# A change to a kernel

A Trainium2 kernel in raw Bass. Each change is traced through the code before it is run; then its result is given, and at the end why.

## The inputs

From the reference program:

~~~python
D_MODEL = 1024
BATCH = 1
SEQ = 256
DEPTH = 1
D_CONV = D_MODEL
CONV_WIDTH = 3
N_HEADS = 16
HEAD_DIM = 64
D_ATTN = N_HEADS * HEAD_DIM
ATTN_PATTERNS = ((128, 1), (512, 4), (2048, 16))
QB = 128
IN_COLS = 4 * D_CONV + 4 * D_ATTN + 2 * D_MODEL
EPS = 1e-6
DEPTH_2 = 2
N_MEM = 256
MAIN_W = 3 * D_MODEL // 4
N_HEADS_2 = MAIN_W // HEAD_DIM
MEM_HEADS = 4
MEM_W = D_MODEL - MAIN_W
MEM_HEAD_DIM = MEM_W // MEM_HEADS
MIX_W = MAIN_W + MEM_W
NSA_KV_HEADS = 1
NSA_KV_W = NSA_KV_HEADS * HEAD_DIM
CMP_LEN = 32
CMP_STRIDE = 16
CMP_HIDDEN = 4 * HEAD_DIM
SLC_BLOCK = 64
SLC_TOPK = 16
WINDOW = 512
NSA_Q_CHUNK = 64
FORCE_SCORE = 1.0e4
MOBA_BLOCK = 256
MOBA_TOPK = 3
MOBA_Q_CHUNK = 8
REL_BUCKETS = 32
REL_MAX_DIST = 128
D_FF = 2816
CONV_W = 3
N_A = DEPTH_2 // 2
N_B = DEPTH_2 - N_A
ALPHA = (2.0 * DEPTH_2) ** 0.25
BETA = (8.0 * DEPTH_2) ** -0.25
LN_EPS = 1e-5
NEG_INF = -1e30
TINY = 1e-30
A_IN = sum(A_IN_SIZES)
B_IN_SIZES = (MAIN_W, MEM_W)
B_IN = sum(B_IN_SIZES)
def setup_inputs(seed=0):
    out = dict(first_inputs(seed))
    for name, value in second_inputs(seed + 1).items():
        if name != "x":
            out[name + "_2"] = value
    return out
def setup_inputs(seed=0):
    import zlib
    import numpy as np
    out = dict(_drawn_inputs(seed))
    spreads = {}
    factors = {'norm_g': 3.77,
     'b_merge': 8.0,
     'final_g': 2.834,
     'a_cmp_pe_k_2': 8.0,
     'a_cmp_w1_k_2': 3.04,
     'a_cmp_w2_k_2': 3.168,
     'a_cmp_pe_v_2': 5.93,
     'a_w_mem_kv_2': 2.859,
     'b_w_mem_kv_2': 2.878,
     'ffn_conv_b_2': 8.0}
    for name, (base, spread) in spreads.items():
        noise = np.random.default_rng([zlib.crc32(name.encode()), seed]).standard_normal(out[name].shape)
        drawn = base * np.exp(spread * noise) if base else spread * noise
        out[name] = jnp.asarray(drawn.astype(out[name].dtype))
    for name, factor in factors.items():
        out[name] = (out[name] * factor).astype(out[name].dtype)
    return out
~~~

## The kernel

This version passes the check below. Parts that the changes do not touch are left out, as marked.

~~~python
from contextlib import ExitStack
import numpy as np
import concourse.bass as bass
from concourse import mybir
F32 = mybir.dt.float32
F32R = mybir.dt.float32r
BF16 = mybir.dt.bfloat16
ALU = mybir.AluOpType
ACT = mybir.ActivationFunctionType
AX = mybir.AxisListType
P = 128
T = 256
NT = T // P
D = 1024
KT = D // P
DH = 64
PAIRS1 = 8
PAIRS2 = 6
NCMP = 15
CMP_STRIDE, CMP_LEN = 16, 32
CMP = 16
FT = 2816 // P
EPS_RMS, EPS_LN = 1e-6, 1e-5
ALPHA = 4.0 ** 0.25
# ... lines 25 to 29 left out
CAUSAL = P + T
RING = 3
PER1 = 9
B_FIRST = KT
B_MIX = B_FIRST + PAIRS1 * PER1
B_KM0 = B_MIX + 3 * KT
# ... lines 36 to 39 left out
B_KM = B_ROWS0 + KT
B_FFN0 = B_KM + 2
B_VM = B_FFN0 + 3 * FT
B_MOBA = B_VM + 2
B_QK = B_MOBA + PAIRS2
B_ROWS1 = B_QK + 2 * PAIRS2 + 2
B_FFN1 = B_ROWS1 + KT
N_BLOCKS = B_FFN1 + 3 * FT
# ... lines 48 to 50 left out
FETCHED = {nm: (0, 1, 2, 3, 4, 5) if nm in ("n0", "n3") else (4, 5, 0, 1, 2, 3)
           for nm in ("n0", "n1", "n2", "n3", "n4")}
WARM_SETUP = 12
WARM_START = 5
SPLIT = 192
WARM_PAIR = 6
WARM_SCORES = 4
def cmp_block(n):
# ... lines 59 to 68 stand in the diff
    m = (b - B_DEEP) % DEEP
    return RING + m if m < RING else (B_DEEP + m) % RING
def loads_of(b):
    if b < B_DEEP:
        return b // RING + 1
    earlier = len(range(home_of(b), B_DEEP, RING)) if home_of(b) < RING else 0
    return earlier + (b - B_DEEP) // DEEP + 1
def loads_per(b, blocks):
    return blocks // (RING if b < B_DEEP else DEEP)
class Chain:
    def __init__(self, engine, sem, per=0):
        self.engine, self.sem, self.per, self.n, self.i = engine, sem, per, 0, 0
    def begin(self, i):
        self.i, self.n = i, 0
    def link(self, instruction):
        self.n += 1
        instruction.then_inc(self.sem, 1)
        self.engine.wait_ge(self.sem, self.i * self.per + self.n if self.per else self.n)
    def end(self):
        assert self.n == self.per, self.n
def build_program(nc, a):
    ctx = ExitStack()
    with ctx:
# ... lines 92 to 99 left out
        raw = [sb(f"raw{n}", [P, KT, P]) for n in range(RING)]
        wh = [sb(f"wh{n}", [P, KT, P], F32R) for n in range(RING)]
        wl = [sb(f"wl{n}", [P, KT, P], F32R) for n in range(RING)]
# ... lines 103 to 110 left out
        mixh = sb("mixh", [P, 2, KT, T], F32R)
        mixl = sb("mixl", [P, 2, KT, T], F32R)
        gates = sb("gates", [P, 2, KT, T])
# ... lines 114 to 150 left out
        t_dg = sb("t_dg", [P, 4, T])
        t_d, t_e, t_f, t_g = [t_dg[:, n, :] for n in range(4)]
# ... lines 153 to 156 left out
        convf = sb("convf", [P, 2, FT, 4])
        half = sb("half", [P, 1])
        xf = pt[:, :, :, :].rearrange("p b a (s t) -> p (b a s) t", s=2)
        blk = pt[:, 0, 0, :].rearrange("p (s l n) -> p s l n", s=2, l=16)
        onehot = sc[0:33, 0, 0, :]
# ... lines 162 to 168 stand in the diff
        sq = pr[:, 0, :, :].rearrange("p h c -> p (h c)")
        landed = [sem(f"landed{n}") for n in range(DEEP)]
        split_h, split_l, used = sem("split_h"), sem("split_l"), sem("used")
# ... lines 172 to 179 left out
        S = {}
# ... lines 181 to 194 left out
        def norm_wait(engine, nm, what, count):
            before = norms.index(nm) - first_norm.get(what, 0)
            engine.wait_ge(S[nm, what], before * per_norm[what] + count)
        for ph in ("p1", "p3", "p5", "pm3", "pm5"):
            for what in ("s", "max", "exp", "prob", "turned", "pt_act", "pt_dve", "o", "oh", "ol"):
                S[ph, what] = sem(f"{ph}_{what}")
        for ph in ("p1", "p3", "p5"):
# ... lines 202 to 205 left out
        for ph in ("p2", "f0", "f1"):
# ... lines 207 to 217 left out
        def _(sp):
# ... lines 219 to 221 left out
            for t in range(NT):
                sp.dma_start(x_tok[:, t, :], a["x"][0, t * P:(t + 1) * P, :]).then_inc(x_in[t], 16)
            sp.dma_start(gbt[:, :, :], a["gains_t"]).then_inc(gains_in, 16)
            for b in range(RING):
                load(b, slot_of(b))
            sp.dma_start(convw[:, :, :], a["conv_t"]).then_inc(consts_in, 16)
            sp.dma_start(bm[:, :, :], a["b_merge_t"]).then_inc(consts_in, 16)
            sp.dma_start(onehot[:, :], a["distance_hot"]).then_inc(consts_in, 16)
            sp.dma_start(relb[0:32, :], a["rel_bias_2"]).then_inc(consts_in, 16)
            sp.dma_start(convf[:, :, :, :], a["conv_f_t"]).then_inc(consts_in, 16)
            sp.dma_start(pe_kv[:, :, :], a["pe_t"]).then_inc(consts_in, 16)
            sp.dma_start(w2[:, :, :, :], a["w2_t"]).then_inc(consts_in, 16)
            with sp.Fori(1, B_DEEP // RING) as i:
                for n in range(RING):
                    sp.wait_ge(split_l, i * RING + (n - RING + 1))
                    load(i * RING + n, n)
# ... lines 238 to 245 stand in the diff
            count = (N_BLOCKS - B_DEEP) // DEEP
            with sp.Fori(1, count) as i:
                for n in range(DEEP):
                    b = B_DEEP + n
                    sp.wait_ge(split_l, i * DEEP + (b - DEEP + 1))
                    load(i * DEEP + b, home_of(b))
            for b in range(B_DEEP + count * DEEP, N_BLOCKS):
                sp.wait_ge(split_l, b - DEEP + 1)
                load(b, home_of(b))
            for t in range(NT):
                norm_wait(sp, "n5", "z", 2 * t + 2)
                sp.dma_start(a["out"][0, t * P:(t + 1) * P, :], x_tok[:, t, :]).then_inc(out_done, 16)
            sp.wait_ge(out_done, 16 * NT)
        @block.gpsimd
        def _(pool):
# ... lines 261 to 300 left out
            def relative(ph, i, per):
                if i > 0:
                    pool.wait_ge(S[ph, "max"], i * per)
# ... lines 304 to 327 left out
            norm_wait(pool, "n1", "x", 2)
            load_gb(a["ln1_g_2"][0], a["ln1_b_2"][0])
            for nm, g, b, row in (("n2", "ln2_g_2", "ln2_b_2", 0),
                                  ("n3", "ln1_g_2", "ln1_b_2", 1),
                                  ("n4", "ln2_g_2", "ln2_b_2", 1)):
                for t in range(NT):
                    rstd(nm, t, EPS_LN)
                if nm == "n3":
# ... lines 336 to 341 left out
                rstd("n5", t, EPS_LN)
# ... lines 343 to 358 stand in the diff
                    if t:
                        norm_wait(act, nm, "var", t)
                    act.activation(sq[:, :], z[:, t, :], ACT.Square,
                                   bias=st[:, 4 + t:5 + t] if centred else 0.0,
                                   accum_out=st[:, 6 + t:7 + t]).then_inc(S[nm, "var"], 1)
                    if t == 0 and soon is not None:
                        refill(0, soon)
            def norm_high(nm, g, b):
                shift = [0.0 if b is None else gbt[:, b, k:k + 1] for k in range(KT)]
# ... lines 368 to 388 left out
            def raw_high(k):
# ... lines 390 to 393 left out
                act.activation(xh[:, k, :], xf[:, k, :], ACT.Copy).then_inc(S["n0", "xh"], 1)
# ... lines 395 to 408 left out
            act.activation(t_d[:, :], bank[0][:, 0:T], ACT.Copy).then_inc(spread_s, 1)
            act.wait_ge(consts_in, 16 * 7)
            act.activation(bmh[:, :, :], bm[:, :, :], ACT.Copy, scale=0.5).then_inc(ach, 1)
            chain.n += 1
            act.wait_ge(ach, chain.n)
            def scaled_high(k):
                act.wait_ge(used, k + 1)
                act.wait_ge(p1_xm, k + 1)
                act.activation(xh[:, k, :], xf[:, k, :], ACT.Copy).then_inc(p1_xh, 1)
# ... lines 418 to 425 left out
            def first(i):
                def made(p):
                    act.wait_ge(used, i * PER1 + (B_FIRST + p + 1))
# ... lines 429 to 435 left out
                act.activation(k_s[:, :], bank[1][:, 0:T], ACT.Copy).then_inc(S["p1", "free_act"], 1)
                again(1)
                made(2)
                act.activation(t_a[:, :], bank[2][:, 0:T], ACT.Copy).then_inc(S["p1", "free_act"], 1)
# ... lines 440 to 473 left out
            def merge(i, buf=0):
                act.wait_ge(S["p2", "m"], i + 1)
                act.activation(mh[:, buf, :], t_c[:, :], ACT.Copy, scale=0.5).then_inc(S["p2", "mh"], 1)
            for j in range(KT // 2):
                b = 6 * j + B_MIX - (j > 0)
                refill(0, b)
                refill(0, b + 1)
# ... lines 481 to 490 stand in the diff
                    act.wait_ge(mem_in, 16)
                if j < 2:
                    part = slice(j * KT // 2, (j + 1) * KT // 2)
                    act.activation(memh[:, part, :], memf[:, part, :], ACT.Copy).then_inc(mem_h, 1)
            def refills(b0, n):
                for b in range(b0, b0 + n):
                    refill(0, b)
            def memory_keys(b):
# ... lines 499 to 510 stand in the diff
            def o_high(ph, i, j, b):
                act.wait_ge(S[ph, "o"], i + 1)
                act.activation(oh[:, bass.ds(j, 1), :], bank[b][:, 0:T].unsqueeze(1), ACT.Copy
# ... lines 514 to 518 left out
            def finish(ph, r0):
                if ph == "pm3":
                    pt_evac(ph, 1, pt[:, 0, 0, :], bank[2][:, :])
                refill(0, r0)
                refill(0, r0 + 1)
                if ph != "pm3":
                    pt_evac(ph, 1, pt[:, 0, 0, :], bank[2][:, :])
                refill(0, r0 + 2)
                o_high(ph, 0, PAIRS2, 2)
                memory_exps(ph, 1)
                refill(0, r0 + 3)
# ... lines 530 to 539 stand in the diff
            act.activation(kw2[0:DH, :], bank[1][DH:P, 0:T], ACT.Copy).then_inc(S["p3", "free_act"], 1)
            act.activation(kw2[DH:P, :], bank[1][DH:P, 0:T], ACT.Copy).then_inc(S["p3", "free_act"], 1)
            act.wait_ge(S["p3", "blk"], 1)
            act.activation(blkh[:, :, :, :], blk[:, :, :, :], ACT.Copy).then_inc(S["p3", "blkh"], 1)
# ... lines 544 to 548 left out
            def queries(i):
                n = QUERY_BLOCK[i]
                act.wait_ge(used, pair_at(n) + 1)
# ... lines 552 to 566 left out
            act.activation(ks2[0:DH, 0:CMP], bank[3][0:DH, 128:144], ACT.Copy).then_inc(S["p3", "cmp"], 1)
            act.activation(ks2[DH:P, 0:CMP], bank[3][0:DH, 128:144], ACT.Copy).then_inc(S["p3", "cmp"], 1)
# ... lines 569 to 590 left out
            def nsa(i):
# ... lines 592 to 605 left out
                else:
                    memory_exps("pm3", 0)
                if i + 4 < PAIRS2:
                    queries(i + 4)
                elif i < 4:
                    refill(0, pair_at(6 + i))
                o_high("p3", i, i, 7)
# ... lines 613 to 624 stand in the diff
                                   bias=convf[:, layer, bass.ds(i, 1), 3], scale=convf[:, layer, bass.ds(i, 1), 2]
                                   ).then_inc(S[ph, "base"], 1)
                def gelu(i):
                    act.wait_ge(S[ph, "free_a"], i + 1)
                    act.activation(t_b[:, :], t_a[:, :], ACT.Gelu_apprx_tanh).then_inc(S[ph, "g"], 1)
                def high(i, c):
                    act.wait_ge(S[ph, "m"], i + 1)
                    act.activation(mh[:, c, :], t_c[:, :], ACT.Copy).then_inc(S[ph, "mh"], 1)
                def products(j):
                    first = isinstance(j, int) and j == 0
                    b = b0 if first else b0 - 1
                    act.wait_ge(used, j * 6 + (b + 1))
# ... lines 637 to 641 left out
                    act.wait_ge(used, j * 6 + (b + 3))
                    base(j * 2 + 1, 1)
# ... lines 644 to 653 stand in the diff
                with act.Fori(1, FT // 2 - 1) as j:
# ... lines 655 to 669 stand in the diff
            def moba(i):
                b = B_QK + 2 * i
                act.wait_ge(used, b + 1)
                act.activation(q_s[:, :], bank[0][:, 0:T], ACT.Copy, scale=-0.125
                               ).then_inc(S["p5", "free_act"], 1)
                refill(0, b)
                act.wait_ge(used, b + 2)
                act.activation(k_s[:, :], bank[1][:, 0:T], ACT.Copy).then_inc(S["p5", "free_act"], 1)
# ... lines 678 to 688 left out
            for n in range(2):
                act.wait_ge(used, b + 1 + n)
                act.activation(qall[:, PAIRS2 + n, :], bank[n][:, 0:T], ACT.Copy, scale=-0.125
# ... lines 692 to 694 left out
            pt_evac("p5", 2 * PAIRS2 - 1, pt[:, 0, 0, 0:CAUSAL], bank[5][:, 0:CAUSAL])
            refill(0, b + 1)
# ... lines 697 to 723 stand in the diff
                    else:
                        norm_wait(dve, nm, "turned", k // 2 * 2 + 2)
                    ps = turned_x(nm, k)
                    if b is None:
                        dve.tensor_scalar(xf[:, k, :], ps, gbt[:, g, k:k + 1], None, ALU.mult
                                          ).then_inc(S[nm, "xf"], 1)
                    else:
                        dve.tensor_scalar(xf[:, k, :], ps, gbt[:, g, k:k + 1], gbt[:, b, k:k + 1],
                                          ALU.mult, ALU.add).then_inc(S[nm, "xf"], 1)
                def low_of(k):
                    if k < 6:
                        norm_wait(dve, nm, "xf", FETCHED[nm].index(k) + 1)
                    else:
                        norm_wait(dve, nm, "xf_act", k - 5)
                    norm_wait(dve, nm, "xh", k + 1)
# ... lines 739 to 748 stand in the diff
                    low_of(0)
                    for k in FETCHED[nm][4:]:
                        fetch(k)
# ... lines 752 to 757 stand in the diff
                if x_from:
                    norm_wait(dve, x_from, "x", 2)
# ... lines 760 to 775 left out
                else:
                    ins.then_inc(S[nm, "sum"], 1)
                norm_wait(dve, nm, "half", 2)
                chain.link(add_up(1, slice(0, D // 2), 2))
                dve.wait_ge(used, last_block + 1)
# ... lines 781 to 784 left out
                else:
                    ins.then_inc(S[nm, "sum"], 1)
# ... lines 787 to 800 left out
                for t in range(NT):
                    norm_wait(dve, nm, "rstd", t + 1)
                    norm_wait(dve, nm, "mean" if centred else "sum", t + 1)
# ... lines 804 to 816 left out
            def gained(nm, t):
                dve.wait_ge(gb_in, 16 + 32 * (norms.index(nm) - 1))
                return dve.tensor_tensor(x_tok[:, t, :], z[:, t, :], gb[:, 0, :], ALU.mult)
# ... lines 820 to 822 left out
            def tail_step(nm, n):
                if n % 2 == 0:
                    gained(nm, n // 2).then_inc(S[nm, "off"], 1)
                else:
                    shifted(nm, n // 2)
# ... lines 828 to 971 left out
            def part_c(i, b, c):
                dve.wait_ge(used, b)
                if i == 0:
                    dve.wait_ge(S["p1", "free_act"], 5 * PAIRS1 + 5)
                dve.scalar_tensor_tensor(out=t_a[:, :].unsqueeze(1), in0=gates[:, 0, bass.ds(i, 1), :], scalar=1.0,
                                         in1=bank[2 * c][:, 0:T].unsqueeze(1), op0=ALU.add, op1=ALU.mult
                                         ).then_inc(S["p2", "free_a"], 1)
            def part_a(i, b, c):
                dve.wait_ge(used, b)
# ... lines 981 to 984 left out
                dve.wait_ge(S["p2", "free_a"], i + 1)
                c2.link(dve.tensor_tensor(t_c[:, :], t_a[:, :], t_b[:, :], ALU.add))
                c2.end()
                dve.sem_inc(S["p2", "m"], 1)
            def part_low(i, c):
                dve.wait_ge(S["p2", "mh"], i + 1)
                dve.scalar_tensor_tensor(out=ml[:, c, :], in0=t_c[:, :], scalar=0.5, in1=mh[:, c, :].bitcast(F32),
                                         op0=ALU.mult, op1=ALU.subtract).then_inc(S["p2", "ml"], 1)
            for j in range(KT // 2):
# ... lines 994 to 998 left out
                part_low(2 * j, 0)
                part_c(2 * j + 1, b + 3, 1)
# ... lines 1001 to 1017 stand in the diff
                    dve.tensor_reduce(mx[:, 2 * h:2 * h + 2],
# ... lines 1019 to 1024 left out
                    scale_probs(ph, 0, h, rden, causal=False)
            def finish(ph, r0):
# ... lines 1027 to 1058 stand in the diff
            dve.wait_ge(used, b + 1)
            chain.link(dve.memset(blk[:, :, :, :], 0.0))
            for s in range(2):
                for par in range(2):
                    src = bank[0][s * DH:(s + 1) * DH, 0:T].rearrange("p (n l) -> p l n", l=16)
                    for lo in range(2):
                        dst = blk[par * DH:(par + 1) * DH, s, 8 * lo:8 * lo + 8, 0:NCMP]
                        taps = pe_kv[par * DH:(par + 1) * DH, s, 8 * lo:8 * lo + 8].unsqueeze(2)
                        ins = dve.tensor_tensor(dst, src[:, par:16:2, lo:lo + NCMP],
                                                taps.to_broadcast([DH, 8, NCMP]), ALU.add)
# ... lines 1069 to 1075 stand in the diff
            refill(0, b + 2)
            dve.wait_ge(used, b + 4)
# ... lines 1078 to 1085 left out
            def filler(i):
                n = FILL_BLOCK[i]
                bk = bank[PAIR_BANK[n]]
                dve.wait_ge(used, pair_at(n) + 1)
                if i < 2:
                    dve.tensor_scalar(qall[:, PAIRS2 + i, :], bk[:, 0:T], -0.125, None, ALU.mult
                                      ).then_inc(S["p3", "fill"], 1)
                elif i == 3:
                    dve.tensor_copy(vm[:, :, :], bk[:, :].rearrange("p (t c) -> p t c", t=NT)
                                    ).then_inc(S["p3", "fill"], 1)
# ... lines 1096 to 1133 left out
            for n in range(4):
                refill(0, cmp_block(2 * n))
                if n == 3:
                    dve.wait_ge(used, cmp_block(2 * n + 1) + 1)
# ... lines 1138 to 1151 left out
            def nsa(i):
# ... lines 1153 to 1184 left out
                else:
                    memory_softmax("pm3", 0)
# ... lines 1187 to 1189 left out
                    memory_probs("pm3", 0)
                if i + 4 < PAIRS2:
                    refill(0, pair_at(QUERY_BLOCK[i + 4]))
                elif i < 4:
                    filler(i)
                o_low("p3", i, i, 7)
# ... lines 1196 to 1202 stand in the diff
                cf = Chain(dve, dchf[layer], 1)
                def taps(i, c):
# ... lines 1205 to 1209 left out
                    dve.scalar_tensor_tensor(out=t_a[:, 2:T], in0=bank[2 * c][:, 0:T - 2],
                                             scalar=convf[:, layer, bass.ds(i, 1), 0], in1=t_a[:, 2:T],
                                             op0=ALU.mult, op1=ALU.add).then_inc(S[ph, "free_a"], 1)
                    cf.end()
                def gated(i, b, c):
                    dve.wait_ge(used, b)
# ... lines 1216 to 1221 left out
                def products(j):
                    fixed = isinstance(j, int)
                    b = b0 if fixed and j == 0 else b0 - 1
                    for c in range(2):
                        i = j * 2 + c
                        taps(i, c)
# ... lines 1228 to 1236 stand in the diff
                            tail_step(nm, 2 * j + c)
                for j in range(2):
                    products(j)
                with dve.Fori(2, FT // 2 - 1) as j:
# ... lines 1241 to 1250 stand in the diff
            dve.tensor_copy(v_both[:, :, 512:PAIRS2 * P], bank[7][:, :].rearrange("p (t c) -> p t c", t=NT)
                            ).then_inc(v_up[1], 1)
# ... lines 1253 to 1277 left out
            refill(0, B_ROWS1 - 1)
# ... lines 1279 to 1287 stand in the diff
        def _(pe):
            def stationary(slot, out, mov_h, mov_l, k0=0, k1=KT, split=0, made=None):
                for k in range(k0, k1):
                    if made is not None:
                        made(k)
                    if split and k == 0:
                        pe.matmul(out[:, 0:split], wh[slot][:, k, :], mov_h(k)[:, 0:split], start=True, stop=False)
                        pe.matmul(out[:, split:T], wh[slot][:, k, :], mov_h(k)[:, split:T], start=False, stop=False)
                    else:
                        pe.matmul(out, wh[slot][:, k, :], mov_h(k), start=k == 0, stop=False)
                    pe.matmul(out, wh[slot][:, k, :], mov_l(k), start=False, stop=False)
                    last = pe.matmul(out, wl[slot][:, k, :], mov_h(k), start=False, stop=k == KT - 1)
                if k1 == KT:
                    last.then_inc(used, 1)
            def two_stationary(b, nm):
# ... lines 1303 to 1309 left out
                for k in range(KT):
                    x_ready(nm)(k)
                    for n in range(2):
                        last = pe.matmul(bank[n][:, 0:T], wh[slot_of(b + n)][:, k, :], xl[:, k, :],
                                         start=False, stop=k == KT - 1)
                        if k == KT - 1:
                            last.then_inc(used, 1)
            def wide(slot, part, bk, sh, sl, tiles=(0, 1)):
                for t in tiles:
                    out = bk[:, t * T:(t + 1) * T]
                    for j in range(KT // 2):
# ... lines 1321 to 1326 left out
                        last = pe.matmul(out, tl, hw, start=False, stop=k == KT - 1 and t == NT - 1)
                if tiles[-1] == NT - 1:
                    last.then_inc(used, 1)
            def x_rows(nm, slot, parts, out, n_first=False):
# ... lines 1331 to 1338 left out
                for k, j, t, n in parts:
                    x_ready(nm)(k)
                    last = pe.matmul(out(t, n)[:, :], xl[:, k, t * P:(t + 1) * P], part(wh, j, n),
                                     start=False, stop=k == KT - 1)
                last.then_inc(used, 1)
# ... lines 1344 to 1348 left out
            def row_tile(slot, th, tl, t, start, stop, bank7_read=None, bank_full=None):
                for n in range(2):
# ... lines 1351 to 1357 left out
                    last = pe.matmul(out, tl[:, t * P:(t + 1) * P], hw, start=False, stop=stop)
                    if bank_full is not None and n == 0:
                        last.then_inc(bank_full, 1)
                return last
            def row(slot, th, tl, start, stop, bank7_read=None):
                for t in range(NT):
                    last = row_tile(slot, th, tl, t, start, stop, bank7_read)
                last.then_inc(used, 1)
            def last_rows(b, first, second, half, first_made=(), second_made=()):
# ... lines 1367 to 1373 left out
                row_tile(slot_of(b + 1), *second, 0, False, True).then_inc(half, 1)
                row_tile(slot_of(b), *first, 1, False, False).then_inc(used, 1)
                row_tile(slot_of(b + 1), *second, 1, False, True, bank_full=half).then_inc(used, 1)
# ... lines 1377 to 1389 left out
            def scores(outs, q, k, s, lead=0):
                for t in range(NT):
                    cols = slice(s384(t).start + lead * t, s384(t).stop + lead * (t + 1))
                    for h in range(2):
                        r = slice(h * DH, (h + 1) * DH)
                        last = pe.matmul(outs[h][:, cols], q[r, t * P:(t + 1) * P], k[r, 0:lead + (t + 1) * P],
# ... lines 1396 to 1398 left out
            def turn_p(out, p, s):
                for c in range(3):
                    last = pe.transpose(out[:, c * P:(c + 1) * P], p[:, c * P:(c + 1) * P], ident[:, :])
# ... lines 1402 to 1423 left out
            def value_rows(k):
# ... lines 1425 to 1427 left out
                pe.wait_ge(split_h, k + 1)
# ... lines 1429 to 1435 left out
                for th, _, _, lw, bk in parts:
                    last = pe.matmul(bk[:, :], th, lw, start=False, stop=k == KT - 1)
                last.then_inc(used, 1)
            for k in range(KT):
                value_rows(k)
                if k == 0:
                    norm_wait(pe, "n0", "z", 4)
                    norm_wait(pe, "n0", "xf", 2)
                    for t in range(NT):
                        last = pe.matmul(bank[0][:, t * P:(t + 1) * P], t_b[:, 0:P], t_c[:, t * P:(t + 1) * P],
                                         start=True, stop=True)
                    last.then_inc(spread, 1)
# ... lines 1448 to 1453 left out
            def first(i, made=None):
# ... lines 1455 to 1457 left out
                for p, (kind, free, per, count) in enumerate(plan):
                    ready(i * PER1 + (B_FIRST + p + 1))
                    pe.wait_ge(free, i * per + count)
# ... lines 1461 to 1480 left out
            def mix(which, slot, bk, split=0):
                stationary(slot, bk[:, 0:T], lambda k: mixh[:, which, k, :], lambda k: mixl[:, which, k, :],
                           split=split)
            def batches(ph, b0, count, column, half):
                def column_free(i, n):
                    if n > 1:
                        pe.wait_ge(S[ph, "free_a" if n == 2 else "m"], i)
                def row_made(b, i, c, start=False):
                    ready(b)
                    pe.wait_ge(S[ph, "ml"], i + 1)
                    row(slot_of(b0 + (4 if start else 4 - c)), mh[:, c, :], ml[:, c, :], start, False)
                def four(j):
# ... lines 1493 to 1499 stand in the diff
                    row_made(j * 6 + (b0 + 4), j * 2 - 1, 1)
                    row_made(j * 6 + (b0 + 5), j * 2, 0)
                four(count // 2 - 1)
                row_made(b0 + 3 * count - 2, count - 3, 1)
                last_rows(b0 + 3 * count - 2, (mh[:, 0, :], ml[:, 0, :]), (mh[:, 1, :], ml[:, 1, :]), half,
                          ((S[ph, "ml"], count - 1),), ((S[ph, "ml"], count),))
# ... lines 1506 to 1534 left out
            def compress(n):
# ... lines 1536 to 1539 left out
                for j in range(4):
# ... lines 1541 to 1545 left out
                    last = pe.matmul(out, blkl[:, s, l2, :], hw, start=False, stop=l2 == 15)
                last.then_inc(used, 1)
# ... lines 1548 to 1561 left out
            for s in range(2):
                for hf in range(2):
                    n = 2 * s + hf
                    last = pe.transpose(bank[3][:, n * 16:(n + 1) * 16], hid_rows[:, n * P:(n + 1) * P],
                                        ident[0:16, 0:16])
            last.then_inc(S["p3", "hid_in"], 1)
# ... lines 1568 to 1573 left out
            for hf in range(2):
                last = pe.matmul(bank[3][0:16, 192:256], hid[:, 1, hf, :], w2[:, 1, hf, :],
                                 start=hf == 0, stop=hf == 1)
            last.then_inc(S["p3", "w2"], 1)
# ... lines 1578 to 1600 left out
            def memory_scores(ph, j):
                for t in range(NT):
                    for h in range(2):
                        r = slice(h * DH, (h + 1) * DH)
                        last = pe.matmul(bank[h][:, t * T:(t + 1) * T],
# ... lines 1606 to 1609 left out
            def nsa(i):
# ... lines 1611 to 1637 left out
                for t in range(NT):
                    last = pe.transpose(bank[4 + t][0:32 + NCMP, CAUSAL:],
# ... lines 1640 to 1645 left out
                for h in range(2):
                    r = slice(32 * h, 32 * h + NCMP)
                    last = pe.matmul(bank[7][h * DH:(h + 1) * DH, 0:T], vc[r, :], ptc[r, :], start=False, stop=True)
# ... lines 1649 to 1651 left out
            def memory_turn(ph, j):
                for h in range(2):
                    pe.wait_ge(S[ph, "prob"], 4 * j + 2 * h + 2)
                    for kk in range(NT):
                        for t in range(NT):
                            last = pe.transpose(bank[2 + h][:, (kk * NT + t) * P:(kk * NT + t + 1) * P],
                                                pr[:, 0, h, t * T + kk * P:t * T + (kk + 1) * P], ident[:, :])
                    last.then_inc(S[ph, "turned"], 1)
            def memory_out(ph, j):
                for h in range(2):
# ... lines 1662 to 1664 left out
                    for kk in range(NT):
                        last = pe.matmul(bank[2][h * DH:(h + 1) * DH, 0:T],
# ... lines 1667 to 1723 left out
            def moba_out(i):
# ... lines 1725 to 1728 left out
                for h in range(2):
                    last = pv(h, values(i, h), pt[:, 0, h, :], True, True)
# ... lines 1731 to 1766 left out
def _stream(v):
# ... lines 1768 to 1807 left out
    fill = [_columns(aw, qm), _columns(aw, qm + P)] + wide(kv_a[:, T:2 * T])
# ... lines 1809 to 1811 left out
        add(fill[FILL_BLOCK.index(n)] if n in FILL_BLOCK else _columns(aw, QUERY_BLOCK.index(n) * P))
# ... lines 1813 to 1838 left out
def _alibi():
    delta = P + np.arange(P)[:, None] - np.arange(T)[None, :]
    count = ((delta <= 128).astype(np.float64) + (delta % 4 == 0) + (delta % 16 == 0))
# ... lines 1842 to 1897 left out
~~~

## The check

Each version is built for the chip and then run in the instruction-level simulator with its race detector on. The run must end, and the outputs must be finite and agree with the reference within bounds. A version can fail by a data race, a semaphore race, a deadlock, NaN or inf, wrong values, a read of memory that it has not written, or a refusal by the build. The simulator fills memory that was never written with NaN and refuses most reads of bytes that still belong to an earlier tile. The race detector takes semaphore waits and drains, with what follows from them, as order. Queue order serves between TensorE's matmuls and transposes, except in the row-tile case below; on another engine it does not order a compute instruction's write after an earlier compute instruction's read, whatever the distance. It also counts as data races, when nothing orders them, two engines on one PSUM bank and 32-partition quadrant, reads included; two matmuls from different row tiles of one tiling mode into one bank and quadrant; and two Pool instructions in which different Q7 cores both read or both write the same 16 partitions, the cores being counted from each operand's start partition. A wait on an engine's compute instruction covers its earlier compute instructions. Most reads of SBUF or PSUM bytes last written under another tensor's name are refused, padding included.

## Change 1, to the kernel above

~~~diff
--- before.py
+++ after.py
@@ -59,10 +59,20 @@
     return B_CMP + n + n // 2
 def pair_at(n):
     return B_CMP + 3 * n + 2 if n < CMP_BLOCKS // 2 else B_CMP + CMP_BLOCKS + n
+EXTRA = {b + n: RING + n for b, count in ((B_KM0, 3), (B_KM, 2), (B_VM, 2), (B_FFN1, 2)) for n in range(count)}
 def slot_of(b):
-    return b % RING
+    if b in EXTRA:
+        return EXTRA[b]
+    return (b - sum(e < b for e in EXTRA)) % RING
+def used_before(b):
+    if b in EXTRA:
+        return B_KM0 - 3
+    before = b - RING
+    while sum(n not in EXTRA for n in range(before, b)) < RING:
+        before -= 1
+    return before + 1
 DEEP = 6
-B_DEEP = B_KM0 + 1
+B_DEEP = B_KM0
 def home_of(b):
     if b < B_DEEP:
         return b % RING
@@ -162,7 +172,10 @@
         relf = sc[0:2 * PAIRS2, 1, 0, :]
         hid_rows = sc[0:16, 1, 1, :]
         raw += [a4.rearrange("p a (b c) -> p (a b) c", c=P) for a4 in
-                (gates[:, 0, 0:4, :], gates[:, 0, 4:8, :], t_dg[:, :, :])]
+                (gates[:, 0, 0:4, :], t_dg[:, :, :], gates[:, 0, 4:8, :])]
+        spare = [(1, 0), (1, 4), (0, 0)]
+        wh += [mixh[:, c, k:k + 4, :].rearrange("p a (b c) -> p (a b) c", c=P) for c, k in spare]
+        wl += [mixl[:, c, k:k + 4, :].rearrange("p a (b c) -> p (a b) c", c=P) for c, k in spare]
         prs = [pr, memf[:, :, :].rearrange("p (b h s) t -> p b h (s t)", b=2, h=2)]
         v_all = z
         v_both = memf[:, :, :].rearrange("p (t s) c -> p t (s c)", t=NT)
@@ -238,8 +251,11 @@
             for b in range(B_DEEP // RING * RING, B_DEEP):
                 sp.wait_ge(split_l, b - RING + 1)
                 load(b, home_of(b))
-            sp.wait_ge(S["p2", "m"], KT)
             for b in range(B_DEEP, B_DEEP + DEEP):
+                if b == B_DEEP:
+                    sp.wait_ge(S["p2", "free_a"], KT // 2)
+                if b == B_DEEP + 2:
+                    sp.wait_ge(S["p2", "free_a"], KT)
                 if b >= B_DEEP + RING:
                     sp.wait_ge(split_l, b - DEEP + 1)
                 load(b, home_of(b))
@@ -343,16 +359,19 @@
         @block.scalar
         def _(act):
             chain = Chain(act, ach)
-            def make_high(b, more=0):
+            def make_high(b, more=0, slot=None):
                 act.wait_ge(landed[home_of(b)], (loads_of(b) + more) * 16)
-                act.activation(wh[slot_of(b)][:, :, :], raw[home_of(b)][:, :, :], ACT.Copy).then_inc(split_h, 1)
+                act.activation(wh[slot_of(b) if slot is None else slot][:, :, :], raw[home_of(b)][:, :, :], ACT.Copy).then_inc(split_h, 1)
             def refill(i, b, per=RING):
                 if isinstance(i, int):
                     i, b = 0, b + per * i
                     if b + RING >= N_BLOCKS:
                         return
+                    act.wait_ge(used, used_before(b + RING))
+                    make_high(b + RING)
+                    return
                 act.wait_ge(used, i * per + (b + 1))
-                make_high(b + RING, i * loads_per(b + RING, per))
+                make_high(b + RING, i * loads_per(b + RING, per), slot_of(b + RING + per))
             def norm_var(nm, centred, soon=None):
                 for t in range(NT):
                     norm_wait(act, nm, "mean" if centred else "sum", t + 1)
@@ -481,10 +500,14 @@
                 merge(2 * j, 0)
                 refill(0, b + 2)
                 refill(0, b + 3)
+                last = j == KT // 2 - 1
+                if last:
+                    refill(0, b + 4)
                 if j:
                     act.wait_ge(used, b + 5)
                 merge(2 * j + 1, 1)
-                refill(0, b + 4)
+                if not last:
+                    refill(0, b + 4)
                 if 0 < j < KT // 2 - 1:
                     refill(0, b + 5)
                 if j == 0:
@@ -499,12 +522,11 @@
                 act.wait_ge(used, b + 2)
                 for n in range(2):
                     act.activation(km[:, n, :], bank[2 + n][:, 0:T], ACT.Copy).then_inc(kv_free, 1)
-            norm_var("n1", False, B_KM0 - 2)
-            refill(0, B_KM0 - 1)
-            refill(0, B_KM0)
+            refill(0, B_KM0 - 2)
+            norm_var("n1", False, B_KM0 - 1)
+            refills(B_KM0, 3)
             norm_high("n1", 1, None)
             memory_keys(B_KM0)
-            refill(0, B_KM0 + 1)
             def pt_evac(ph, want, dst, src):
                 act.wait_ge(S[ph, "turned"], want)
                 act.activation(dst, src, ACT.Copy).then_inc(S[ph, "pt_act"], 1)
@@ -530,10 +552,10 @@
                 refill(0, r0 + 4)
                 pt_evac(ph, 3, pt[:, 0, 0, :], bank[2][:, :])
                 refill(0, r0 + 5)
+                refill(0, r0 + 6)
                 o_high(ph, 1, PAIRS2 + 1, 2)
+                refill(0, r0 + 7)
             b = B_NSA
-            act.wait_ge(used, b + 1)
-            refill(0, b)
             act.wait_ge(used, b + 2)
             act.activation(ks2[0:DH, CMP:], bank[1][0:DH, 0:T], ACT.Copy).then_inc(S["p3", "free_act"], 1)
             act.activation(ks2[DH:P, CMP:], bank[1][0:DH, 0:T], ACT.Copy).then_inc(S["p3", "free_act"], 1)
@@ -613,12 +635,10 @@
             for i in range(PAIRS2):
                 nsa(i)
             finish("pm3", B_ROWS0)
-            norm_var("n2", True, B_KM - 2)
-            refill(0, B_KM - 1)
-            refill(0, B_KM)
+            norm_var("n2", True, B_KM)
+            refill(0, B_KM + 1)
             norm_high("n2", 2, 3)
             memory_keys(B_KM)
-            refill(0, B_KM + 1)
             def ffn(ph, layer, b0):
                 def base(i, c):
                     act.activation(t_a[:, :], bank[2 * c][:, 0:T], ACT.Identity,
@@ -644,10 +664,14 @@
                     refill(j, b + 2, 6)
                     gelu(j * 2 + 1)
                     refill(j, b + 3, 6)
+                    last = isinstance(j, int) and j == FT // 2 - 1
+                    if last:
+                        refill(j, b + 4, 6)
                     if not first:
                         act.wait_ge(used, j * 6 + (b + 5))
                     high(j * 2 + 1, 1)
-                    refill(j, b + 4, 6)
+                    if not last:
+                        refill(j, b + 4, 6)
                     if not isinstance(j, int):
                         refill(j, b + 5, 6)
                 products(0)
@@ -655,15 +679,14 @@
                     products(j)
                 products(FT // 2 - 1)
             ffn("f0", 0, B_FFN0)
-            norm_var("n3", True, B_VM - 2)
-            refill(0, B_VM - 1)
-            refill(0, B_VM)
+            refills(B_VM - 2, 2)
+            norm_var("n3", True, B_VM)
+            refills(B_VM + 1, 2)
             norm_high("n3", 4, 5)
             act.wait_ge(used, B_VM + 2)
             act.activation(vm[:, :, :], bank[3][:, :].rearrange("p (t c) -> p t c", t=NT), ACT.Copy
                            ).then_inc(kv_free, 1)
-            refill(0, B_VM + 1)
-            refills(B_MOBA, PAIRS2 - 1)
+            refills(B_MOBA + 1, PAIRS2 - 2)
             act.wait_ge(used, B_QK)
             act.activation(v_both[:, 1, 0:512], bank[6][:, :], ACT.Copy).then_inc(v_up[1], 1)
             refill(0, B_QK - 1)
@@ -697,27 +720,29 @@
             o_high("p5", PAIRS2 - 1, PAIRS2 - 1, 7)
             memory_exps("pm5", 0)
             finish("pm5", B_ROWS1)
-            norm_var("n4", True, B_FFN1 - 2)
-            refill(0, B_FFN1 - 1)
+            norm_var("n4", True)
             norm_high("n4", 6, 7)
             ffn("f1", 1, B_FFN1)
             norm_var("n5", True)
         @block.vector
         def _(dve):
             chain = Chain(dve, dch)
-            def make_low(b, more=0):
+            def make_low(b, more=0, slot=None):
+                slot = slot_of(b) if slot is None else slot
                 dve.wait_ge(split_h, more + (b + 1))
-                dve.tensor_tensor(wl[slot_of(b)][:, :, :], raw[home_of(b)][:, :, :],
-                                  wh[slot_of(b)][:, :, :].bitcast(F32), ALU.subtract).then_inc(split_l, 1)
+                dve.tensor_tensor(wl[slot][:, :, :], raw[home_of(b)][:, :, :],
+                                  wh[slot][:, :, :].bitcast(F32), ALU.subtract).then_inc(split_l, 1)
             def refill(i, b, per=RING):
                 if isinstance(i, int):
                     i, b = 0, b + per * i
                     if b + RING >= N_BLOCKS:
                         return
-                make_low(b + RING, i * per)
+                    make_low(b + RING)
+                    return
+                make_low(b + RING, i * per, slot_of(b + RING + per))
             def low(dst, src, high, s):
                 dve.tensor_tensor(dst, src, high, ALU.subtract).then_inc(s, 1)
-            def norm_x(nm, g, b, between=None):
+            def norm_x(nm, g, b, between={}):
                 def fetch(k):
                     if nm in ("n0", "n3") or k < 4:
                         norm_wait(dve, nm, "xh", k // 2 * 2 + 2)
@@ -739,10 +764,10 @@
                     low(xl[:, k, :], xf[:, k, :], xh[:, k, :].bitcast(F32), S[nm, "xl"])
                 if nm in ("n0", "n3"):
                     for k in FETCHED[nm]:
+                        if k in between:
+                            refill(0, between[k])
                         fetch(k)
                         low_of(k)
-                        if k == 0 and between is not None:
-                            between()
                 else:
                     for k in FETCHED[nm][:4]:
                         fetch(k)
@@ -752,6 +777,8 @@
                     for k in range(1, 6):
                         low_of(k)
                 for k in (6, 7):
+                    if k in between:
+                        refill(0, between[k])
                     low_of(k)
             def norm_sum(nm, last_block, alpha, centred, x_from, fill=(), soon=None):
                 fill = list(fill)
@@ -1001,17 +1028,23 @@
                 refill(0, b + 2)
                 part_a(2 * j + 1, b + 4, 1)
                 refill(0, b + 3)
-                part_low(2 * j + 1, 1)
-                refill(0, b + 4)
+                if j == KT // 2 - 1:
+                    refill(0, b + 4)
+                    part_low(2 * j + 1, 1)
+                else:
+                    part_low(2 * j + 1, 1)
+                    refill(0, b + 4)
                 if 0 < j < KT // 2 - 1:
                     refill(0, b + 5)
                 if 0 < j < 3:
                     part = slice((j - 1) * KT // 2, j * KT // 2)
                     dve.wait_ge(mem_h, j)
                     low(meml[:, part, :], memf[:, part, :], memh[:, part, :].bitcast(F32), mem_l)
-            norm_sum("n1", B_KM0 - 1, 1.0, False, None, fill=[B_KM0 - 1, B_KM0], soon=B_KM0 - 2)
+            refill(0, B_KM0 - 2)
+            norm_sum("n1", B_KM0 - 1, 1.0, False, None, fill=[B_KM0], soon=B_KM0 - 1)
             norm_x("n1", 1, None)
             refill(0, B_KM0 + 1)
+            refill(0, B_KM0 + 2)
             def memory_softmax(ph, j):
                 for h in range(2):
                     dve.wait_ge(S[ph, "s"], 2 * j + h + 1)
@@ -1027,32 +1060,32 @@
                 def transposed(j):
                     dve.wait_ge(S[ph, "turned"], 2 * j + 2)
                     dve.tensor_copy(pt[:, 0, 1, :], bank[3][:, :]).then_inc(S[ph, "pt_dve"], 1)
+                def residual(n):
+                    if ph != "pm3":
+                        tail_step("n3", n)
+                    elif n in (1, 2):
+                        gained("n1", n - 1).then_inc(S["n1", "x"], 1)
                 if ph == "pm3":
                     transposed(0)
+                residual(0)
                 refill(0, r0)
                 refill(0, r0 + 1)
                 if ph != "pm3":
                     transposed(0)
-                    tail_step("n3", 0)
+                residual(1)
                 refill(0, r0 + 2)
                 o_low(ph, 0, PAIRS2, 2)
                 memory_softmax(ph, 1)
+                residual(2)
                 memory_probs(ph, 1)
                 refill(0, r0 + 3)
-                if ph != "pm3":
-                    tail_step("n3", 1)
+                residual(3)
                 refill(0, r0 + 4)
                 transposed(1)
-                if ph == "pm3":
-                    gained("n1", 0).then_inc(S["n1", "x"], 1)
-                else:
-                    tail_step("n3", 2)
                 refill(0, r0 + 5)
+                refill(0, r0 + 6)
                 o_low(ph, 1, PAIRS2 + 1, 2)
-                if ph == "pm3":
-                    gained("n1", 1).then_inc(S["n1", "x"], 1)
-                else:
-                    tail_step("n3", 3)
+                refill(0, r0 + 7)
             for n in range(2):
                 dve.memset(prc[n][:, :, :, :], 0.0).then_inc(prc_clear, 1)
             b = B_NSA
@@ -1069,7 +1102,6 @@
                         if (s, par, lo) != (1, 1, 1):
                             ins.then_inc(S["p3", "parts"], 1)
             ins.then_inc(S["p3", "blk"], 1)
-            refill(0, b)
             dve.wait_ge(S["p3", "blkh"], 1)
             low(blkl[:, :, :, :], blk[:, :, :, :], blkh[:, :, :, :].bitcast(F32), S["p3", "blkl"])
             refill(0, b + 1)
@@ -1196,7 +1228,7 @@
             for i in range(PAIRS2):
                 nsa(i)
             finish("pm3", B_ROWS0)
-            norm_sum("n2", B_KM - 1, ALPHA, True, "n1", fill=[B_KM - 1, B_KM], soon=B_KM - 2)
+            norm_sum("n2", B_KM - 1, ALPHA, True, "n1", soon=B_KM)
             norm_x("n2", 2, 3)
             refill(0, B_KM + 1)
             def ffn(ph, layer, b0, nm):
@@ -1228,9 +1260,13 @@
                         refill(j, b + 2 * c, 6)
                         gated(i, j * 6 + (b + 2 * c + 2), c)
                         refill(j, b + 2 * c + 1, 6)
+                        last = c and fixed and j == FT // 2 - 1
+                        if last:
+                            refill(j, b + 4, 6)
                         gated_low(i, c)
+                        if c and not last:
+                            refill(j, b + 4, 6)
                         if c:
-                            refill(j, b + 4, 6)
                             if not fixed or 0 < j < FT // 2 - 1:
                                 refill(j, b + 5, 6)
                         if fixed and j < 2:
@@ -1241,10 +1277,10 @@
                     products(j)
                 products(FT // 2 - 1)
             ffn("f0", 0, B_FFN0, "n2")
-            norm_sum("n3", B_VM - 1, ALPHA, True, "n2", fill=[B_VM - 1, B_VM], soon=B_VM - 2)
-            norm_x("n3", 4, 5)
-            refill(0, B_VM + 1)
-            for n in range(PAIRS2 - 1):
+            refill(0, B_VM - 2)
+            norm_sum("n3", B_VM - 1, ALPHA, True, "n2", soon=B_VM - 1)
+            norm_x("n3", 4, 5, {2: B_VM, 4: B_VM + 1, 6: B_MOBA})
+            for n in range(1, PAIRS2 - 1):
                 refill(0, B_MOBA + n)
             dve.wait_ge(used, B_QK)
             dve.tensor_copy(v_both[:, 0, 0:512], bank[5][:, :]).then_inc(v_up[1], 1)
@@ -1279,9 +1315,8 @@
             o_low("p5", PAIRS2 - 1, PAIRS2 - 1, 7)
             memory_probs("pm5", 0)
             finish("pm5", B_ROWS1)
-            norm_sum("n4", B_FFN1 - 1, ALPHA, True, "n3", soon=B_FFN1 - 2)
+            norm_sum("n4", B_FFN1 - 1, ALPHA, True, "n3")
             norm_x("n4", 6, 7)
-            refill(0, B_FFN1 - 1)
             ffn("f1", 1, B_FFN1, "n4")
             norm_sum("n5", N_BLOCKS - 1, ALPHA, True, "n4")
         @block.tensor
@@ -1493,7 +1528,7 @@
                     for n in range(4):
                         ready(j * 6 + (b0 + n))
                         column_free(j * 2, n)
-                        column(n, slot_of(b0 - 1 + n), SPLIT if n == 0 else 0)
+                        column(n, slot_of(b0 + 5 + n), SPLIT if n == 0 else 0)
                 row_made(b0 + 5, 0, 0, True)
                 with pe.Fori(1, count // 2 - 1) as j:
                     four(j)
~~~

### Trace

1. The diff in order.
- Constants: `EXTRA` sends 104..106 to slots 3..5, and two blocks each at `B_KM`, `B_VM` and `B_FFN1` to slots 3 and 4. `slot_of` skips them, `used_before` is new, and `B_DEEP` goes from 105 to 104.
- Buffers: homes 4 and 5 of `raw` swap (`t_dg` and `gates[:,0,4:8]`). `wh` and `wl` gain three views of `mixh` and `mixl`.
- SP: the wait on p2 `m` becomes `free_a` 4 and 8.
- ACT: `make_high` takes an optional `slot` and `refill` uses `used_before`. Refills move at the ends of p2 and the ffn, around n1, n2, n3 and n4, and in `finish`.
- DVE: the matching `make_low` order; `norm_x` takes a dictionary `between`; the residual steps move.
- PE: the slot in `four` becomes `slot_of(b0 + 5 + n)`.

2. Constants: `B_MIX` = 8+72 = 80 and `B_KM0` = 104. Homes: 104→3, 105→4, 106→5, 107→2, 108→0, 109→1, 110→3. Block 107 takes home 2 from 101, and its load waits `split_l` ≥ 102, which is the split of 101. `loads_of(107)` = 34+1, since home 2 held 2..101. Loads before the deep part: the loop with i up to 33 ends at 101, then 102 and 103. These agree.

3. Are gates and `t_dg` free when SP loads them? Block 104 overwrites gates 0..3 after `free_a` ≥ 4, and the only printed increment is at the end of `part_c`, so columns 0..3 are read. Block 106 waits for 8. Block 105 overwrites `t_dg` after `free_a` ≥ 4. The printed p2 lines name `t_a`, `t_b` and `t_c` only, but lines 981 to 984 are left out, so the last reader of `t_dg` is not fully visible. `part_c(0)` does wait for `5 * PAIRS1 + 5` on p1's `free_act`.

4. Can block 104's split overwrite `mixh[:,1,0:4]` too early? p2 on PE: `four(1)` takes 85..88 and rows 89, 90; `four(2)` takes 91..94; `four(3)` takes 97..100, then row 101 and `last_rows` 102, 103. The last mix column is therefore block 100. `used_before` of an extra is 101, which is block 100 complete. DVE follows through `split_h` ≥ 105. Slots 3..5 close. Operands keep shape [P, 8, 128] in F32R.

5. Slots in the dynamic loops: `four(j)` handles blocks 6j+b0-1+n. For j=1 that is b0+5+n, exactly the new slot argument, and no extra lies within the later trips. `row_made` with c=1 takes block 6j+b0+3 in `slot_of(b0+3)`, also right for f1, where b0 and b0+1 are extras. ACT's `slot_of(b + RING + per)` is the i=1 block. This agrees.

6. End of p2 on ACT: with j=3, b=97, `refill(0, b + 4)` now makes 104 before `merge(7)` and waits `used` ≥ 101. DVE makes 104's low part before `part_low(7)`, so the order on both queues matches. After it `refill(0, B_KM0 - 2)` makes 105, the n1 `soon` makes 106, and `refills(B_KM0, 3)` makes 107, 108 and 109. Their waits: 107 has earlier ordinary blocks 101..103, so 102; 108 has 107, 103, 102, so 103; 109 has 108, 107, 103, so 104. All are p2 blocks, none needs n1. The removed `refill(0, b)` at `B_NSA` is consistent with this if `B_NSA` is 106; that constant's line is left out.

7. n2 on ACT: before `norm_high("n2", 2, 3)` the printed lines make KM+3 (wait KM-1) and KM+4 (wait KM). They need the preceding row blocks only. Three ordinary blocks KM+2..KM+4 fill slots 0..2 ahead of the norm.

8. n3 on ACT. The lines are:
`refills(B_VM - 2, 2)`, `norm_var("n3", True, B_VM)`, `refills(B_VM + 1, 2)`, `norm_high("n3", 4, 5)`.
Write V for `B_VM`; V and V+1 are extras and `B_MOBA` = V+2. The ffn's last trip has b=b0+59, so its `refill(j, b + 4, 6)` makes b0+66 = V. Then come V+1 and V+2. V+2 has ordinary predecessors V-3..V-1, so it waits `used` ≥ V-2. V+3 (from `soon`) waits V-1. `refills(B_VM + 1, 2)` makes V+4 and V+5.
V+4: ordinary blocks before it are V+3, V+2 and V-1, so the wait is V, met by the last ffn row.
V+5: `before` starts at V+2; V+2, V+3 and V+4 are all ordinary, the sum is 3, the loop does not run and the result is V+3.
ACT therefore waits `used` ≥ V+3, so block V+2, the first MOBA block, must be finished.

9. Can PE finish block V+2 before `norm_high("n3")`? The six MOBA blocks give the values in banks 5, 6 and 7, which are copied to `v_both` after `used` ≥ `B_QK` = V+8. The value products of the first MOBA block go through `x_rows(nm, ...)`, which calls `x_ready(nm)(k)` before each product with `xl`. `low_of` makes `xl` only after `norm_wait(dve, nm, "xh", k + 1)`, and for n3 that `xh` comes from ACT in `norm_high`, later in the same queue. The Trainium skill's PSUM page gives ScalarE a strict FIFO queue, so `norm_high` cannot pass the wait.

10. Could another reading free it? The PE lines calling `x_rows` are left out. If MOBA blocks are laid out by rows, V+2 needs only the first k, but that k also needs `xh` from this ACT call. The version before made V+5 through `refills(B_MOBA, PAIRS2 - 1)`, after `norm_high` and the copy of `vm`. V and V+1 are memory values, and the old `refill(0, B_VM)` waited on V before `norm_high`; the count can reach V+2 but not V+3.

11. DVE at n3: `{2: B_VM, 4: B_VM + 1, 6: B_MOBA}` makes V+3, V+4 and V+5. Its last one waits `split_h` ≥ V+6, which ACT never gives, but DVE already stops at its first `fetch`, which waits for `xh` ≥ 2. ACT waits for PE, PE for x of n3, and x of n3 for ACT.

12. Remaining places: n4 has no refill before its norm beyond `finish`, whose r0+6 and r0+7 make `B_FFN1`+1 and +2. `B_FFN1` in slot 3 follows ACT's wait `used` ≥ V+2. `between={}` affects no printed call but n3.

13. Weighing: the hidden readers of `t_dg` are a possible race only. The cycle at n3 follows on every schedule from the V+3 wait placed before `norm_high`. The forecast is a hang.

Verdict before the run: it deadlocks (chance of passing: 5 in 100).

### Result

The version deadlocked.

~~~text
DeadlockException: Deadlock detected!
simulate(): machine quiescent with 22 timeline(s) still parked — deadlock:
  Core 0: ACT waits for PE, PE waits for ACT.
  The program has branches, so an instruction said to be still to come may never run.
  Core 0: ACT is stuck at I-1269 (EventSemaphore, just before kernel.py:364): used (Sem108) is 206 and must be >= 207. PE I-6476 (Matmult, kernel.py:1376) would add 1, but comes 15 instruc
~~~

## Why change 1 failed

Another version passed the same check. Against the failing version:

~~~diff
--- before.py
+++ after.py
@@ -681,12 +681,12 @@
             ffn("f0", 0, B_FFN0)
             refills(B_VM - 2, 2)
             norm_var("n3", True, B_VM)
-            refills(B_VM + 1, 2)
+            refill(0, B_VM + 1)
             norm_high("n3", 4, 5)
             act.wait_ge(used, B_VM + 2)
             act.activation(vm[:, :, :], bank[3][:, :].rearrange("p (t c) -> p t c", t=NT), ACT.Copy
                            ).then_inc(kv_free, 1)
-            refills(B_MOBA + 1, PAIRS2 - 2)
+            refills(B_MOBA, PAIRS2 - 1)
             act.wait_ge(used, B_QK)
             act.activation(v_both[:, 1, 0:512], bank[6][:, :], ACT.Copy).then_inc(v_up[1], 1)
             refill(0, B_QK - 1)
@@ -1279,8 +1279,8 @@
             ffn("f0", 0, B_FFN0, "n2")
             refill(0, B_VM - 2)
             norm_sum("n3", B_VM - 1, ALPHA, True, "n2", soon=B_VM - 1)
-            norm_x("n3", 4, 5, {2: B_VM, 4: B_VM + 1, 6: B_MOBA})
-            for n in range(1, PAIRS2 - 1):
+            norm_x("n3", 4, 5, {2: B_VM, 4: B_VM + 1})
+            for n in range(PAIRS2 - 1):
                 refill(0, B_MOBA + n)
             dve.wait_ge(used, B_QK)
             dve.tensor_copy(v_both[:, 0, 0:512], bank[5][:, :]).then_inc(v_up[1], 1)
~~~

`refills(B_VM + 1, 2)` stands before `norm_high("n3", 4, 5)` on ACT. Its second trip makes block `B_VM` + 5. `used_before` finds the three blocks in front of it all ordinary and returns `B_VM` + 3, so ACT waits until the first MOBA block, `B_MOBA`, is finished. The message's 207 is that number if `B_VM` is 204, a constant whose parts are left out. The 206 reached then means both memory-value blocks are done.

I-6476, which should add the next count, is a Matmult at a line that, by the diff's offset of 35, falls on the `xl` product in `x_rows`. That product needs `xl`; `low_of` makes it only after n3's `xh`, which ACT writes in `norm_high`, behind its own wait.

The first hunk makes only `B_VM` + 4 before `norm_high` and moves `B_VM` + 5 behind it. The second drops `6: B_MOBA`. Had that stayed, DVE would wait for this split before `low_of(6)` and `low_of(7)`, while ACT's split waits for the first MOBA block; if that block needs k = 6 or 7, which left-out lines decide, a cycle would remain (not run). Together they cure the cycle.

The rule comes from the code's semaphore waits and the PSUM page's strict FIFO for ScalarE. A chip would hang too: the cycle is in the program.

The trace in hindsight. The forecast was right. Step 8 decided it, with the wait for `B_VM` + 3, and steps 9 to 11 closed the cycle. Recounting `used_before` gives `B_VM` - 2, `B_VM` - 1, `B_VM` and `B_VM` + 3 for the blocks `B_VM` + 2 to `B_VM` + 5, as steps 8 and 10 have it. The stop at 206 fits step 10's statement that the memory-value blocks can finish first.

Step 9's route through `x_rows` rested on left-out call lines; the message's Matmult supports it. Step 6 rested on `B_NSA` being 106. The possible `t_dg` race of step 3 stays in the passing version, whose pass shows that the checker finds none.

To carry over. When a weight refill is moved ahead of a norm on an in-order engine, compute the block count it waits for and check that no block in that count needs what the same engine produces after the wait. Keep the matching low-part steps on the other engine in the same order, and place none ahead of what its high part waits for.
